# A change to a kernel

A Trainium2 kernel in raw Bass for eight cores. Each change is traced through the code before it is run; then its result is given, and at the end why.

## The inputs

From the reference program:

~~~python
D_MODEL = 1024
BATCH = 4
SEQ = 4096
DEPTH = 1
HEAD_DIM_A = 64
N_HEADS_A = 8
WIDTH_A = N_HEADS_A * HEAD_DIM_A
DILATED_BRANCHES = ((128, 1), (512, 4), (2048, 16))
N_HEADS_B = 8
QK_NOPE_DIM = 64
QK_ROPE_DIM = 32
V_HEAD_DIM = 64
QK_HEAD_DIM_B = QK_NOPE_DIM + QK_ROPE_DIM
Q_LORA_RANK = 768
KV_LORA_RANK = 256
WIDTH_B = N_HEADS_B * V_HEAD_DIM
ROPE_THETA = 10000.0
MIX_WIDTH = WIDTH_A + WIDTH_B
D_FF = 4 * D_MODEL
REL_BUCKETS = 32
REL_MAX_DIST = 2048
Q_BLOCK = 128
EPS = 1e-6
IN_SPLITS = (WIDTH_A, WIDTH_A, WIDTH_A, Q_LORA_RANK, KV_LORA_RANK, QK_ROPE_DIM)
IN_WIDTH = sum(IN_SPLITS)
def setup_inputs(seed: int = 0) -> dict:
    key = jax.random.key(seed)
    ks = jax.random.split(key, 20)
    f32 = jnp.float32
    def nrm(k, shape, fan_in):
        return jax.random.normal(k, shape, f32) * (fan_in ** -0.5)
    def gain(k, n):
        return 1.0 + 0.05 * jax.random.normal(k, (n,), f32)
    x = jax.random.normal(ks[0], (BATCH, SEQ, D_MODEL), f32)
    offset = jax.random.randint(ks[1], (BATCH, 1), 0, 1024, dtype=jnp.int32)
    positions = jnp.arange(SEQ, dtype=jnp.int32)[None, :] + offset
    return {
        "x": x,
        "positions": positions,
        "norm_mix_g": gain(ks[2], D_MODEL),
        "w_in": nrm(ks[3], (D_MODEL, IN_WIDTH), D_MODEL),
        "qnorm_a_g": gain(ks[4], HEAD_DIM_A),
        "knorm_a_g": gain(ks[5], HEAD_DIM_A),
        "rel_bias": 0.5 * jax.random.normal(ks[6], (REL_BUCKETS, N_HEADS_A), f32),
        "cq_norm_g": gain(ks[7], Q_LORA_RANK),
        "ckv_norm_g": gain(ks[8], KV_LORA_RANK),
        "w_uq": nrm(ks[9], (Q_LORA_RANK, N_HEADS_B * QK_HEAD_DIM_B), Q_LORA_RANK),
        "w_ukv": nrm(ks[10], (KV_LORA_RANK, N_HEADS_B * (QK_NOPE_DIM + V_HEAD_DIM)), KV_LORA_RANK),
        "qnorm_b_g": gain(ks[11], QK_HEAD_DIM_B),
        "knorm_b_g": gain(ks[12], QK_HEAD_DIM_B),
        "w_o": nrm(ks[13], (MIX_WIDTH, D_MODEL), MIX_WIDTH),
        "norm_ffn_g": gain(ks[14], D_MODEL),
        "w_ff1": nrm(ks[15], (D_MODEL, D_FF), D_MODEL),
        "w_ff2": nrm(ks[16], (D_FF, D_MODEL), D_FF),
    }
~~~

## The kernel

This version passes the check below. Parts that the changes do not touch are left out, as marked.

~~~python
import math
import contextlib
import numpy as np
import concourse.bass as bass
import concourse.mybir as mybir
from concourse.bass_utils import run_bass_kernel_spmd
F32 = mybir.dt.float32
BF16 = mybir.dt.bfloat16
I32 = mybir.dt.int32
AF = mybir.ActivationFunctionType
ALU = mybir.AluOpType
AXX = mybir.AxisListType.X
S = 4096
D = 1024
NOWN = 2048
EPS = 1e-6
LU = 2304
# ... lines 18 to 24 left out
class Arena:
# ... lines 26 to 34 left out
    def b16(self, n, parts=128):
        off = self.alloc(2 * n)
        return self.ap[0:parts, off // 2: off // 2 + n]
    def f32(self, n, parts=128, dt=F32):
        off = self.alloc(4 * n)
        return self.ap[0:parts, off // 2: off // 2 + 2 * n].bitcast(dt)
# ... lines 41 to 44 left out
    def wait_ge(self, sem, value):
        if value > self.known.get(id(sem), 0):
            self.known[id(sem)] = value
            self.e.wait_ge(sem, value)
def r3(ap, b):
    return ap.rearrange("p (a b) -> p a b", b=b)
class Order:
# ... lines 52 to 57 left out
    def add(self, *step):
        self.steps.append(step)
# ... lines 60 to 71 left out
    def later(self, slots, fn):
        self.due.append((self.slot + slots, fn))
# ... lines 74 to 84 left out
            self.turn()
    def cut(self):
# ... lines 87 to 99 stand in the diff
        return [lambda: x(0), lambda: x(1), lambda: (tr(0), x(2)), lambda: (tr(1), x(3)), lambda: tr(2), lambda: tr(3)]
    def normed(tag, s, t):
        b, u = O.ring("P", PB)
# ... lines 103 to 105 left out
        def stats():
            O.add("st", tag, s, t, b, u, n, O.use(6), O.nth("stg"))
        O.later(2, stats)
    def ck(s, j):
        b, u = O.ring("P", PB)
# ... lines 111 to 161 left out
    def slots(s):
        M = s // 2
# ... lines 164 to 176 left out
        out += [lambda j=j: vb(s, j) for j in range(4)]
        if own:
# ... lines 179 to 184 stand in the diff
    for s in range(8):
        main = slots(s)
# ... lines 187 to 197 left out
def units_a(M):
    out = []
    for i in range(max(0, 4 * M - 8), 4 * M + 4):
        for other in (0, 1):
            if other and i < 4 * M - 7:
                continue
            i0, i1 = max(i, 4 * M), min(i + 8 - other, 4 * M + 3) + 1
            out.append((8 * (i // 4) + 4 * other + i % 4, i0 - 4 * M, i1 - 4 * M, 2 * (i0 - i) + other))
    first = [v for v in out if v[0] == 8 * M]
# ... lines 207 to 213 left out
def order_attention(O, kind, tiles, lag):
    groups = []
    for load, M, h, units in tiles:
        f = O.nth("f")
        for k, unit in enumerate(units):
            groups.append((load, M, h, f, unit, k == 0, k == len(units) - 1))
    g0 = O.so_far("g")
    def score(k):
        load, M, h, f, unit, first, last = groups[k]
        g = O.nth("g")
        if first:
            O.add("ld", load + 1)
        O.add("S", kind, g, load, M, h, unit, first)
    def value(k):
        load, M, h, f, unit, first, last = groups[k]
# ... lines 229 to 240 stand in the diff
            if kind == "a":
                O.add("ma", g0 + k, load, unit)
            elif unit[2]:
                O.add("mb", g0 + k, O.nth("mb"), unit)
        if k >= lag:
            value(k - lag)
        O.turn()
    return O.cut()
def order_ffn(O):
    for i in range(16 + 3):
        if i < 16:
            for half in range(2):
                b, u = O.ring("wo", PB)
                O.add("wo", i, half, b, u)
# ... lines 255 to 268 left out
def build_program():
    nc = bass.Bass("TRN2", target_bir_lowering=False)
    def din(name, shape, dt=F32):
        return nc.dram_tensor(name, list(shape), dt, kind="ExternalInput").ap()
    def scratch(name, shape, dt=BF16):
        return nc.dram_tensor(name, list(shape), dt, kind="Internal").ap()
    xr = din("xr", [S, D])
# ... lines 276 to 291 left out
    out_d = nc.dram_tensor("out", [NOWN, D], F32, kind="ExternalOutput").ap()
    uscr = scratch("uscr", [8, 128, LU])
# ... lines 294 to 300 left out
    h1_d = scratch("h1_d", [NOWN, D], F32)
    rd_d = scratch("rd_d", [32, 1024], F32)
    O = Order()
# ... lines 304 to 311 stand in the diff
        arena_t = es.enter_context(nc.sbuf_tensor("arena", [128, ARENA_BYTES // 2], BF16))
        pairT = [es.enter_context(nc.psum_tensor(f"pp{i}", [128, 1024], F32)) for i in range(4)]
        def sem(name):
            return es.enter_context(nc.semaphore(name))
        pairs = [p[:] for p in pairT]
        ps = [pairs[b // 2][:, (b % 2) * 512:(b % 2) * 512 + 512] for b in range(8)]
        full = [sem(f"full{b}") for b in range(8)]
        free = [sem(f"free{b}") for b in range(8)]
        bar = sem("phase_end")
        con_sp, con_gp, con_ms = sem("con_sp"), sem("con_gp"), sem("con_ms")
        w_ck, w_ka, w_cq, w_ukv_in, w_va, w_uq_in, w_qa = (sem(n) for n in (
            "w_ck", "w_ka", "w_cq", "w_ukv_in", "w_va", "w_uq_in", "w_qa"))
# ... lines 324 to 330 stand in the diff
        ck_ss, ck_ln, ck_rs, kr_raw = sem("ck_ss"), sem("ck_ln"), sem("ck_rs"), sem("kr_raw")
        kr_tmp, kr_rot, krs_out = sem("kr_tmp"), sem("kr_rot"), sem("krs_out")
        stat_free = sem("stat_free")
        kb_sq, kst_done, ssk_ln, rk_done = sem("kb_sq"), sem("kst_done"), sem("ssk_ln"), sem("rk_done")
        va_out = [sem(f"va_out{i}") for i in range(2)]
        vb_out = [sem(f"vb_out{i}") for i in range(2)]
        va_one, vb_one = sem("va_one"), sem("vb_one")
        cq_sq, cqs_done, rq_ln, rq_done = sem("cq_sq"), sem("cqs_done"), sem("rq_ln"), sem("rq_done")
        q_sq, q_tmp, q_rope, q_red, q_ln, q_rs, q_n, qb_out = (sem(n) for n in (
            "q_sq", "q_tmp", "q_rope", "q_red", "q_ln", "q_rs", "q_n", "qb_out"))
        ld_in = [sem(f"ld_in{i}") for i in range(2)]
        s_full, e_done, ma_done, mb_done, pv_done = sem("s_full"), sem("e_done"), sem("ma_done"), sem("mb_done"), sem("pv_done")
        oc_done, den_in, rc_done, rd_out, fm_done = sem("oc_done"), sem("den_in"), sem("rc_done"), sem("rd_out"), sem("fm_done")
        rb_bc = [sem(f"rb_bc{i}") for i in range(2)]
# ... lines 345 to 352 stand in the diff
        o_out = [sem(f"o_out{i}") for i in range(2)]
        A = Arena(arena_t, ARENA_BYTES)
        ident, onesblk, tri = A.b16(128), A.b16(128), A.b16(128)
        gcols = A.f32(32)
        ones1 = A.b16(1)
        gkn, seen = A.f32(1), A.f32(32)
        rkB3 = r3(A.f32(256), 8)
        small = A.f32(16)
        base = A.top
        Wck3 = r3(A.b16(8 * 288), 288)
        Wka3, Wva3, Wqa3 = (r3(A.b16(8 * 512), 512) for _ in range(3))
# ... lines 364 to 370 stand in the diff
        lnv = A.f32(512)
        rstd = [A.f32(512) for _ in range(2)]
# ... lines 373 to 375 left out
        junk_c, junk_r = A.b16(256), A.f32(32)
        ckt3 = r3(A.b16(4 * 256), 256)
        ckT3 = r3(A.b16(2 * 512), 512)
        krw3, krt3 = r3(A.f32(128), 32), r3(A.f32(128), 32)
        krm3 = r3(A.f32(128), 32)
        krr3 = r3(A.b16(128), 32)
        krs = A.b16(512)
        sqk = [A.b16(512) for _ in range(2)]
# ... lines 384 to 386 left out
        VbS = [A.b16(8 * 4 * 65).rearrange("p (h n d) -> p h n d", h=8, n=4, d=65) for _ in range(2)]
        cq3, sqc3 = r3(A.b16(6 * 512), 512), r3(A.b16(6 * 512), 512)
# ... lines 389 to 395 left out
        qn3 = [r3(A.b16(768), 96) for _ in range(2)]
        QbS3 = r3(A.b16(8 * 512, parts=96), 512)
        grow = A.f32(64)
        invf_row = A.f32(16)
        end_p = A.top
# ... lines 401 to 408 stand in the diff
        sin_tm, cos_tm = st.f32(512), st.f32(512)
        pti, ptf = st.f32(32, dt=I32), st.f32(32)
        assert st.top <= trig_end
        A.top = base
        mixA3 = r3(A.b16(4 * 2048), 2048)
        mixB3 = r3(A.b16(4 * 2048), 2048)
        mix_end = A.top
        W13 = r3(A.b16(8 * 4096), 4096)
        Wo = A.b16(8 * 1024)
        Wo3 = r3(Wo, 1024)
        w1_end = A.top
        KV = []
# ... lines 421 to 427 stand in the diff
        rcp = [A.f32(8) for _ in range(2)]
        PA = []
        A.top = mix_end
        for i in range(2):
            PA.append(dict(TT=r3(A.b16(2 * NTT), NTT), K=A.b16(S), Q=A.b16(NOWN), V=r3(A.b16(32 * 130), 130)))
        assert A.top <= w1_end
        A.top = w1_end
        W2lo3, W2hi3 = r3(A.b16(24 * 1024), 1024), r3(Wo, 1024)
        hnT4 = A.b16(4 * 8 * 512).rearrange("p (c k t) -> p c k t", c=4, k=8, t=512)
# ... lines 437 to 442 stand in the diff
        def pe_p(q, e):
            for t in plan_p:
                k = t[0]
                if k == "tt":
                    _, h, n, b, u = t
                    w = min(512, LU - n * 512)
# ... lines 449 to 453 left out
                elif k == "tr":
                    _, n, b, u = t
                    q.wait_ge(con_gp, 48)
                    q.wait_ge(xs_done, n + 1)
                    q.wait_ge(free[b], u)
                    pst = ps[b].bitcast(BF16)
                    for kk in range(8):
                        mm = e.transpose(pst[:, kk * 128:(kk + 1) * 128], xs_p[n % 2][:, kk * 128:(kk + 1) * 128], ident)
                    mm.then_inc(full[b], 1)
                elif k == "ck":
# ... lines 464 to 467 left out
                    for kk in range(8):
                        mm = e.matmul(ps[b][:, 0:288], lhsT=xnT3[s % 2][:, kk, j * 128:(j + 1) * 128], rhs=Wck3[:, kk, :],
                                      start=(kk == 0), stop=(kk == 7))
                    mm.then_inc(full[b], 1)
                elif k == "pj":
# ... lines 473 to 477 left out
                    W = Wka3 if tag == "ka" else Wqa3
                    for kk in range(8):
                        mm = e.matmul(ps[b], lhsT=W[:, kk, ft * 128:(ft + 1) * 128], rhs=xnT3[s % 2][:, kk, :],
# ... lines 481 to 488 left out
                elif k == "va":
# ... lines 490 to 492 left out
                    for kk in range(8):
                        mm = e.matmul(ps[b], lhsT=xnT3[s % 2][:, kk, j * 128:(j + 1) * 128], rhs=Wva3[:, kk, :],
                                      start=(kk == 0), stop=(kk == 7))
                    mm.then_inc(full[b], 1)
                elif k == "cq":
# ... lines 498 to 500 left out
                    for kk in range(8):
                        mm = e.matmul(ps[b], lhsT=Wcq3[:, kk, ft * 128:(ft + 1) * 128], rhs=xnT3[0][:, kk, :],
# ... lines 503 to 515 left out
                elif k == "krt":
# ... lines 517 to 520 left out
                    for j in range(4):
                        mm = e.transpose(pst[0:32, j * 128:(j + 1) * 128], krr3[:, j, :], ident)
                    mm.then_inc(full[b], 1)
                elif k == "kb":
# ... lines 525 to 528 left out
                    for kk in range(2):
                        mm = e.matmul(ps[b], lhsT=Wuk3[:, kk, ft * 128:(ft + 1) * 128], rhs=ckT3[:, kk, :],
                                      start=(kk == 0), stop=(kk == 1))
                    mm.then_inc(full[b], 1)
                elif k == "kst":
# ... lines 534 to 537 left out
                    for j in range(4):
                        mm = e.matmul(ps[7][:, j * 8 + 2 * ft:j * 8 + 2 * ft + 2], lhsT=sqk[n % 2][:, j * 128:(j + 1) * 128],
                                      rhs=onesblk[:, 0:128:64], start=True, stop=True)
                    mm.then_inc(kst_done, 1)
                elif k == "cqs":
# ... lines 543 to 545 left out
                    for j in range(4):
                        for ft in range(6):
                            mm = e.matmul(ps[7][:, j:j + 1], lhsT=sqc3[:, ft, j * 128:(j + 1) * 128], rhs=ones1,
                                          start=(ft == 0), stop=(ft == 5))
                    mm.then_inc(cqs_done, 1)
                elif k == "vb":
                    _, s, j, b, u = t
                    q.wait_ge(free[b], u)
                    for kk in range(2):
                        mm = e.matmul(ps[b], lhsT=ckT3[:, kk, j * 128:(j + 1) * 128], rhs=Wuv3[:, kk, :],
                                      start=(kk == 0), stop=(kk == 1))
                    mm.then_inc(full[b], 1)
                elif k == "qb":
# ... lines 559 to 562 left out
                    for b, u, c0, c1 in ((b1, u1, 0, 480), (b2, u2, 480, 768)):
                        q.wait_ge(free[b], u)
                        for kk in range(6):
                            mm = e.matmul(ps[b][:, 0:c1 - c0], lhsT=cq3[:, kk, j * 128:(j + 1) * 128],
                                          rhs=Wuq3[:, kk, c0:c1], start=(kk == 0), stop=(kk == 5))
                        mm.then_inc(full[b], 1)
                elif k == "qtr":
# ... lines 570 to 574 left out
                    for h in range(8):
                        mm = e.transpose(pst[0:96, h * 128:(h + 1) * 128], qn3[w % 2][:, h, :], ident)
                    mm.then_inc(full[b], 1)
        def pe_attention(q, e, plan):
            for t in plan:
                k = t[0]
                if k == "S":
# ... lines 582 to 621 stand in the diff
                                          rhs=pf[:, lo * 128:hi * 128], start=first, stop=stop)
                    mm.then_inc(pv_done, 1)
        def pe_c(q, e):
            for t in plan_c:
                k = t[0]
                if k == "wo":
                    _, i, half, b, u = t
                    q.wait_ge(wo_in, 32)
                    q.wait_ge(free[b], u)
                    for f in range(8):
                        mixed = (mixA3 if f < 4 else mixB3)[:, f % 4, i * 128:(i + 1) * 128]
                        mm = e.matmul(ps[b], lhsT=mixed, rhs=Wo3[:, f, half * 512:(half + 1) * 512],
                                      start=(f == 0), stop=(f == 7))
                    mm.then_inc(full[b], 1)
                elif k == "htr":
                    _, i, b, u = t
                    q.wait_ge(hs_done, i + 1)
                    q.wait_ge(free[b], u)
                    pst = ps[b].bitcast(BF16)
                    for kk in range(8):
                        mm = e.transpose(pst[:, kk * 128:(kk + 1) * 128], xs_c[i % 2][:, kk * 128:(kk + 1) * 128], ident)
                    mm.then_inc(full[b], 1)
                elif k == "up":
# ... lines 645 to 649 left out
                    for kk in range(8):
                        mm = e.matmul(ps[b], lhsT=W13[:, kk, f * 128:(f + 1) * 128], rhs=hnT4[:, c, kk, :],
                                      start=(kk == 0), stop=(kk == 7))
                    mm.then_inc(full[b], 1)
                elif k == "dn":
                    _, c, j, half, b, u = t
                    q.wait_ge(free[b], u)
                    for f in range(32):
# ... lines 658 to 660 left out
                        mm = e.matmul(ps[b], lhsT=hid3[:, f, j * 128:(j + 1) * 128],
                                      rhs=(W2lo3[:, f, :] if f < 24 else W2hi3[:, f - 24, :])[:, half * 512:(half + 1) * 512],
                                      start=(f == 0), stop=(f == 31))
                    mm.then_inc(full[b], 1)
        def act_p(q, e):
# ... lines 666 to 670 left out
            for t in plan_p:
                k = t[0]
                if k == "tt" and t[2] % 2 == 1:
                    _, h, n, b, u = t
                    q.wait_ge(full[b], u + 1)
                    if h >= 2:
                        q.wait_ge(ust_out[h % 2], 16 * (h // 2))
# ... lines 678 to 688 stand in the diff
                    q.wait_ge(x_ss, n + 1)
                    e.activation(out=ln, in_=ss, func=AF.Ln, scale=1.0 / 1024.0, bias=EPS).then_inc(x_ln, 1)
                    q.wait_ge(x_ln, n + 1)
                    e.activation(out=rs, in_=ln, func=AF.Exp, scale=-0.5).then_inc(x_rs, 1)
                elif k == "sq":
# ... lines 694 to 697 left out
                    e.activation(out=sq_p[n % 2], in_=ps[b], func=AF.Square).then_inc(sq_done, 1)
                elif k == "st":
# ... lines 700 to 707 left out
                elif k == "ck":
# ... lines 709 to 712 left out
                    e.activation(out=junk_c, in_=ps[b][:, 0:256], func=AF.Square, accum_out=ssc[:, n:n + 1]).then_inc(ck_ss, 1)
# ... lines 714 to 769 left out
        def act_attention(q, e, plan):
            for t in plan:
# ... lines 772 to 787 stand in the diff
                if t[0] == "hx":
                    i = t[1]
                    ss, ln, rs = (small[:, 4 * (i % 2) + v:4 * (i % 2) + v + 1] for v in range(3))
                    q.wait_ge(free[wo_bank[i, 1][0]], wo_bank[i, 1][1] + 1)
# ... lines 792 to 798 stand in the diff
                    e.activation(out=rs, in_=ln, func=AF.Exp, scale=-0.5).then_inc(h_rs, 1)
                elif t[0] == "up":
# ... lines 801 to 807 left out
        def dve_trig(q, e):
            at = [0]
            def done(i):
# ... lines 811 to 832 left out
        def dve_p(q, e):
# ... lines 834 to 853 left out
            for t in plan_p:
# ... lines 855 to 898 left out
                elif k == "ctr":
# ... lines 900 to 904 left out
                    for kk in range(2):
                        half = e.tensor_scalar(out=ckT3[:, kk, :], in0=pst[:, kk * 512:(kk + 1) * 512],
# ... lines 907 to 937 left out
                elif k == "qn":
# ... lines 939 to 943 left out
                    e.tensor_tensor(out=qn3[w % 2], in0=qf3[w % 3], in1=rqh.unsqueeze(2).to_broadcast([128, 8, 96]),
                                    op=ALU.mult).then_inc(q_n, 1)
# ... lines 946 to 950 left out
        def dve_attention(q, e, plan):
            for t in plan:
                k = t[0]
                if k == "ma":
                    _, g, load, unit = t
                    n, i0, i1, dist = unit
                    ni = i1 - i0
                    q.wait_ge(e_done, g + 1)
# ... lines 959 to 973 stand in the diff
                    q.wait_ge(rd_out, 16 * (f - 1))
                    e.reciprocal(out=rcp[f % 2], in_=den[f % 2]).then_inc(rc_done, 1)
        def dve_c(q, e):
            for t in plan_c:
                k = t[0]
# ... lines 979 to 986 stand in the diff
                    c, j = i // 4, i % 4
                    q.wait_ge(full[b], u + 1)
                    g3 = gcols[:, G_FFN:G_FFN + 8].unsqueeze(2).to_broadcast([128, 8, 128])
                    e.tensor_tensor(out=hnT4[:, c, :, j * 128:(j + 1) * 128], in0=r3(ps[b].bitcast(BF16), 128), in1=g3,
                                    op=ALU.mult).then_inc(free[b], 1)
                elif k == "up":
# ... lines 993 to 1000 left out
                    e.tensor_tensor(out=hid3[:, f, :], in0=rl[n % 2], in1=rl[n % 2], op=ALU.mult).then_inc(hid_done, 1)
                elif k == "dn":
                    _, c, j, half, b, u = t
# ... lines 1004 to 1006 left out
                    hs = h1t[n % 2][:, half * 512:(half + 1) * 512]
                    e.tensor_tensor(out=hs, in0=ps[b], in1=hs, op=ALU.add).then_inc(free[b], 1)
        def gp_p(q, e):
# ... lines 1010 to 1012 left out
            def w_cols(W3, c0, c1, done):
                e.dma_start(out=W3, in_=w_in[:, c0:c1].rearrange("(k p) c -> p k c", p=128)).then_inc(done, 16)
# ... lines 1015 to 1025 left out
            for t in plan_p:
                k = t[0]
# ... lines 1028 to 1034 stand in the diff
                    n0 = 4 * s
                    q.wait_ge(tab_done, 23)
# ... lines 1037 to 1040 left out
                    e.tensor_tensor(out=krm3, in0=krw3, in1=CAk3[:, n0:n0 + 4, :], op=ALU.mult).then_inc(kr_tmp, 1)
                    e.tensor_tensor(out=krt3[:, :, 0:16], in0=krw3[:, :, 16:32], in1=SBk3[:, n0:n0 + 4, 0:16],
                                    op=ALU.mult).then_inc(kr_tmp, 1)
                    e.tensor_tensor(out=krt3[:, :, 16:32], in0=krw3[:, :, 0:16], in1=SBk3[:, n0:n0 + 4, 16:32],
                                    op=ALU.mult).then_inc(kr_tmp, 1)
# ... lines 1046 to 1059 left out
                elif k == "qb":
# ... lines 1061 to 1066 left out
                    e.tensor_tensor(out=qsq3[w % 2], in0=qf, in1=qf, op=ALU.mult).then_inc(q_sq, 1)
# ... lines 1068 to 1071 left out
                    e.tensor_tensor(out=qm3, in0=qf[:, :, 64:96], in1=ca, op=ALU.mult).then_inc(q_tmp, 1)
                    e.tensor_tensor(out=qt3[:, :, 0:16], in0=qf[:, :, 80:96], in1=sa, op=ALU.mult).then_inc(q_tmp, 1)
                    e.tensor_tensor(out=qt3[:, :, 16:32], in0=qf[:, :, 64:80], in1=sb, op=ALU.mult).then_inc(q_tmp, 1)
                    q.wait_ge(q_tmp, 3 * w + 3)
                    q.wait_ge(q_sq, w + 1)
                    e.tensor_tensor(out=qf[:, :, 64:96], in0=qm3, in1=qt3, op=ALU.add).then_inc(q_rope, 1)
            q.wait_ge(con_gp, 48)
# ... lines 1079 to 1087 stand in the diff
                if kind == "a":
                    dst = mixA3[half * 64:half * 64 + 64, h, M * 512:(M + 1) * 512]
                else:
                    dst = mixB3[(h % 2) * 64:(h % 2) * 64 + 64, h // 2, M * 1024 + half * 512:M * 1024 + (half + 1) * 512]
                q.wait_ge(fm_done, 2 * f + half)
                e.tensor_tensor(out=dst, in0=osb[f % 3][0:64, hc], in1=rbc[f % 2][:, hc], op=ALU.mult).then_inc(fm_done, 1)
# ... lines 1094 to 1100 stand in the diff
                            in_=w_o[:, g * 512:(g + 1) * 512].rearrange("(k p) c -> p k c", p=128)).then_inc(wo_in, 16)
# ... lines 1102 to 1135 stand in the diff
            for dst, src in ((pti, postm_d), (invf_row, invf_d), (gcols, gcols_d), (grow, grow_d)):
                e.dma_start(out=dst, in_=src).then_inc(con_sp, 16)
# ... lines 1138 to 1147 stand in the diff
                        q.wait_ge(free[bb], uu + 1)
                    e.dma_start(out=uscr[h], in_=ust[h % 2]).then_inc(ust_out[h % 2], 16)
                elif k == "st":
# ... lines 1151 to 1188 left out
        def load_tile(q, e, load):
            d = ld_in[load % 2]
            if load < 4:
                P = PA[load % 2]
                e.dma_start(out=P["Q"], in_=qa_d[load]).then_inc(d, 16)
                e.dma_start(out=P["K"], in_=ka_d[load]).then_inc(d, 16)
                for hd in range(2):
                    h = 2 * load + hd
                    e.dma_start(out=P["TT"][:, hd, :],
                                in_=bass.AP(uscr.tensor, h * 128 * LU + 127, [[LU - 1, 128], [1, NTT]])).then_inc(d, 16)
                e.dma_start(out=P["V"], in_=va_d[load]).then_inc(d, 16)
            else:
                M, h = (load - 4) // 8, (load - 4) % 8
                P = KV[load % 2]
                nb = 16 * (M + 1)
                r0 = (h % 2) * 64
                e.dma_start(out=P["Q"], in_=qb_d[h][:, M * 1024:(M + 1) * 1024]).then_inc(d, 16)
                e.dma_start(out=P["K"][0:64, 0:nb * 128], in_=kb_d[h // 2][r0:r0 + 64, 0:nb * 128]).then_inc(d, 16)
                e.dma_start(out=P["K"][64:96, 0:nb * 128], in_=kr_d[:, 0:nb * 128]).then_inc(d, 16)
                e.dma_start(out=P["V"][:, 0:nb, :], in_=vb_d[h][:, 0:nb, :]).then_inc(d, 16)
        def sp_attention(q, e, plan, loads):
            for t in plan:
                k = t[0]
                if k == "ld" and t[1] in loads:
                    load = t[1]
                    if load in (2, 3) or load >= 6:
                        q.wait_ge(pv_done, load_end[load - 2] + 1)
                    if load not in loaded:
                        loaded.add(load)
                        load_tile(q, e, load)
                elif k == "oc":
                    _, kind, f, g = t
                    q.wait_ge(oc_done, f + 1)
                    q.wait_ge(rc_done, f - 1)
                    e.dma_start(out=den[f % 2], in_=osb[f % 3][64:65, :]).then_inc(den_in, 16)
                elif k == "rc":
                    f = t[1]
                    q.wait_ge(rc_done, f + 1)
                    e.dma_start(out=rd_d[f].rearrange("(p c) -> p c", c=8), in_=rcp[f % 2]).then_inc(rd_out, 16)
                    q.wait_ge(rd_out, 16 * (f + 1))
                    q.wait_ge(fm_done, 2 * (f - 1))
                    e.dma_start(out=rbc[f % 2], in_=bass.AP(rd_d.tensor, f * 1024, [[0, 64], [1, 1024]])).then_inc(rb_bc[f % 2], 16)
        loaded = set()
        def sp_a(q, e):
            loaded.add(0)
            load_tile(q, e, 0)
            sp_attention(q, e, plan_a, (1, 2, 3, 4))
        def sp_b(q, e):
            sp_attention(q, e, plan_b, tuple(range(5, 20)))
        def sp_c(q, e):
            for t in plan_c:
# ... lines 1240 to 1261 stand in the diff
                elif k == "os":
                    _, c, j = t
                    n = 4 * c + j
                    for half in range(2):
                        q.wait_ge(free[dn_bank[c, j, half][0]], dn_bank[c, j, half][1] + 1)
                    e.dma_start(out=out_d[n * 128:(n + 1) * 128, :], in_=h1t[n % 2]).then_inc(o_out[n % 2], 16)
# ... lines 1268 to 1270 left out
        every = plan_p + plan_a + plan_b + plan_c
        xT_bank = {t[1]: t[2:4] for t in every if t[0] == "tr"}
        cq_bank = {t[1:3]: t[3:5] for t in every if t[0] == "cq"}
        st_use = {t[6]: t[7] for t in every if t[0] == "st"}
# ... lines 1275 to 1336 left out
    mult = ((oc <= 128).astype(np.float32) + ((oc % 4 == 0) & (oc <= 512)).astype(np.float32)
            + ((oc % 16 == 0) & (oc <= 2048)).astype(np.float32))
    oh = np.zeros((32, LU), np.float32)
    oh[t5_bucket(oc), x] = mult * valid
    tri = (np.arange(128)[None, :] >= np.arange(128)[:, None]).astype(np.float32)
# ... lines 1342 to 1344 left out
    for M in range(4):
# ... lines 1346 to 1366 left out
    oh, tri = static_consts()
# ... lines 1368 to 1381 left out
        m.update(xr=np.concatenate([zx if k < 0 else xb[k] for k in order]),
                 pos_tm=np.ascontiguousarray(np.stack([zp if k < 0 else pb[k] for k in order], axis=1)),
                 seen=np.ascontiguousarray(np.tile(np.array([k >= 0 for k in order], f32)[None, :], (128, 1))))
# ... lines 1385 to 1401 left out
~~~

## The check

Each version is built for the chip and then run in the instruction-level simulator with its race detector on. The run must end, and the outputs must be finite and agree with the reference within bounds. A version can fail by a data race, a semaphore race, a deadlock, NaN or inf, wrong values, a read of memory that it has not written, or a refusal by the build. The simulator fills memory that was never written with NaN and refuses most reads of bytes that still belong to an earlier tile. The race detector takes semaphore waits and drains, with what follows from them, as order. Queue order serves between TensorE's matmuls and transposes, except in the row-tile case below; on another engine it does not order a compute instruction's write after an earlier compute instruction's read, whatever the distance. It also counts as data races, when nothing orders them, two engines on one PSUM bank and 32-partition quadrant, reads included; two matmuls from different row tiles of one tiling mode into one bank and quadrant; and two Pool instructions in which different Q7 cores both read or both write the same 16 partitions, the cores being counted from each operand's start partition. A wait on an engine's compute instruction covers its earlier compute instructions. Most reads of SBUF or PSUM bytes last written under another tensor's name are refused, padding included.

## Change 1, to the kernel above

~~~diff
--- before.py
+++ after.py
@@ -87,13 +87,18 @@
         self.settle()
         done, self.steps = self.steps, []
         return done
+SP3 = (0, 1, 3)
 PB = (0, 1, 2, 3)
 TB = (4, 5)
 def order_proj(O):
+    def norm_and_next(n):
+        O.add("xn", n)
+        if n + 5 < 32:
+            O.add("xl", n + 5)
     def rows(s):
         def x(j):
             O.add("x", 4 * s + j)
-            O.later(2, lambda: O.add("xn", 4 * s + j))
+            O.later(2, lambda: norm_and_next(4 * s + j))
         def tr(j):
             b, u = O.ring("T", TB)
             O.add("tr", 4 * s + j, b, u)
@@ -179,6 +184,8 @@
             for j in range(4):
                 out += [lambda j=j: qb(M, j), lambda j=j: normed("qa", s, j)]
         return out
+    for n in range(5):
+        O.add("xl", n)
     for fn in rows(0):
         fn()
         O.turn()
@@ -229,12 +236,13 @@
         O.add("PV", kind, g0 + k, load, M, h, f, unit, first, last, O.so_far("mb"))
         if last:
             O.add("oc", kind, f, g0 + k)
-            O.later(4, lambda: O.add("rc", f))
-            O.later(8, lambda: O.add("fm", kind, f, M, h))
+            O.later(10, lambda: O.add("rc", f))
+            O.later(18, lambda: O.add("fm", kind, f, M, h))
     score(0)
+    score(1)
     for k in range(len(groups) + lag):
-        if k + 1 < len(groups):
-            score(k + 1)
+        if k + 2 < len(groups):
+            score(k + 2)
         if k < len(groups):
             load, M, h, f, unit, first, last = groups[k]
             O.add("E", kind, g0 + k, h, unit)
@@ -304,8 +312,8 @@
     plan_p = order_proj(O)
     tiles_a = [(4 * 0 + p, M, p, units_a(M)) for p in range(4) for M in range(4)]
     tiles_b = [(4 + 8 * M + h, M, h, units_b(M)) for M in range(2) for h in range(8)]
-    plan_a = order_attention(O, "a", tiles_a, 2)
-    plan_b = order_attention(O, "b", tiles_b, 2)
+    plan_a = order_attention(O, "a", tiles_a, 3)
+    plan_b = order_attention(O, "b", tiles_b, 3)
     plan_c = order_ffn(O)
     NSTG = 6
     with contextlib.ExitStack() as es:
@@ -324,7 +332,7 @@
         rb_in, oh_in, rb_exp, eb_done = sem("rb_in"), sem("oh_in"), sem("rb_exp"), sem("eb_done")
         ust_out, tt_dve, tt_act = [sem(f"ust_out{i}") for i in range(2)], sem("tt_dve"), sem("tt_act")
         prep, trig_done, tab_done = sem("prep"), sem("trig_done"), sem("tab_done")
-        x_in = [sem(f"x_in{i}") for i in range(3)]
+        x_in = [sem(f"x_in{i}") for i in range(5)]
         x_ss, x_ln, x_rs, xs_done = sem("x_ss"), sem("x_ln"), sem("x_rs"), sem("xs_done")
         sq_done, rs_done = sem("sq_done"), sem("rs_done")
         stg_out = [sem(f"stg_out{i}") for i in range(NSTG)]
@@ -345,8 +353,8 @@
         w1_in = [sem(f"w1_in{g}") for g in range(8)]
         w2_in = [sem(f"w2_in{g}") for g in range(8)]
         wo_in = sem("wo_in")
-        hx_in = [sem(f"hx_in{i}") for i in range(2)]
-        hs_out = [sem(f"hs_out{i}") for i in range(2)]
+        hx_in = [sem(f"hx_in{i}") for i in range(6)]
+        hs_out = [sem(f"hs_out{i}") for i in range(6)]
         h_ss, h_ln, h_rs, hs_done = sem("h_ss"), sem("h_ln"), sem("h_rs"), sem("hs_done")
         hid_done = sem("hid_done")
         ho_in = [sem(f"ho_in{i}") for i in range(2)]
@@ -364,7 +372,7 @@
         Wcq3 = r3(A.b16(8 * 768), 768)
         Wuk3, Wuv3 = r3(A.b16(2 * 512), 512), r3(A.b16(2 * 512), 512)
         Wuq3 = r3(A.b16(6 * 768), 768)
-        xbuf = [A.f32(1024) for _ in range(3)]
+        xbuf = [A.f32(1024) for _ in range(5)]
         xs_p = [A.b16(1024) for _ in range(2)]
         xnT3 = [r3(A.b16(8 * 512), 512) for _ in range(2)]
         sq_p = [A.b16(512) for _ in range(2)]
@@ -401,8 +409,8 @@
         st = Arena(arena_t, ARENA_BYTES)
         st.top = end_p
         relb, eb = st.f32(8, parts=32), st.b16(8 * 128, parts=32)
+        ust = [st.b16(LU) for _ in range(2)]
         oh = st.b16(LU, parts=32)
-        ust = [st.b16(LU) for _ in range(2)]
         st.top = trig_at
         ang, nf, rr, tt_ = st.f32(512), st.f32(512), st.f32(512), st.f32(512)
         posi = tt_.bitcast(I32)
@@ -421,7 +429,7 @@
         for i in range(2):
             KV.append(dict(K=A.b16(S, parts=96), Q=A.b16(1024, parts=96),
                            V=r3(A.b16(32 * 65), 65)))
-        pb3 = [r3(A.b16(1024), 512) for _ in range(4)]
+        pb3 = [r3(A.b16(1024), 512) for _ in range(6)]
         osb = [A.f32(1024, parts=65) for _ in range(3)]
         rbc = [A.f32(1024, parts=64) for _ in range(2)]
         den = [A.f32(8) for _ in range(2)]
@@ -437,6 +445,8 @@
         xs_c = [A.b16(1024) for _ in range(2)]
         h1t = [A.f32(1024) for _ in range(2)]
         rl = [t.bitcast(F32) for t in xs_c]
+        late = W2lo3[:, 16:24, :].rearrange("p a b -> p (a b)").bitcast(F32)
+        wt = h1t + [late[:, i * 1024:(i + 1) * 1024] for i in range(4)]
         A.top = base
         hid3 = r3(A.b16(32 * 512), 512)
         assert A.top <= mix_end
@@ -582,40 +592,40 @@
                     _, kind, g, load, M, h, unit, first = t
                     if first:
                         q.wait_ge(ld_in[load % 2], ld_need[load])
-                    q.wait_ge(e_done, g - 1)
+                    q.wait_ge(e_done, g - 2)
                     if kind == "a":
                         n, i0, i1, _ = unit
                         P = PA[load % 2]
                         for hd in range(2):
                             rows = slice(hd * 64, hd * 64 + 64)
-                            mm = e.matmul(pairs[g % 2][:, hd * 512 + i0 * 128:hd * 512 + i1 * 128],
+                            mm = e.matmul(pairs[SP3[g % 3]][:, hd * 512 + i0 * 128:hd * 512 + i1 * 128],
                                           lhsT=P["K"][rows, n * 128:(n + 1) * 128],
                                           rhs=P["Q"][rows, M * 512 + i0 * 128:M * 512 + i1 * 128], start=True, stop=True)
                     else:
                         n, i0, _ = unit
                         P = KV[load % 2]
                         for lo, hi in halves(i0):
-                            mm = e.matmul(pairs[g % 2][:, lo * 128:hi * 128], lhsT=P["K"][:, n * 128:(n + 1) * 128],
+                            mm = e.matmul(pairs[SP3[g % 3]][:, lo * 128:hi * 128], lhsT=P["K"][:, n * 128:(n + 1) * 128],
                                           rhs=P["Q"][:, lo * 128:hi * 128], start=True, stop=True)
                     mm.then_inc(s_full, 1)
                 elif k == "PV":
                     _, kind, g, load, M, h, f, unit, first, last, masks = t
                     if first:
-                        q.wait_ge(oc_done, f - 1)
-                    ot = pairs[2 + f % 2]
+                        q.wait_ge(oc_done, f)
+                    ot = pairs[2]
                     if kind == "a":
                         q.wait_ge(ma_done, g + 1)
                         n, i0, i1, _ = unit
                         for hd in range(2):
                             mm = e.matmul(ot[0:65, hd * 512 + i0 * 128:hd * 512 + i1 * 128],
                                           lhsT=PA[load % 2]["V"][:, n, hd * 65:(hd + 1) * 65],
-                                          rhs=pb3[g % 4][:, hd, i0 * 128:i1 * 128], start=first, stop=last)
+                                          rhs=pb3[g % 6][:, hd, i0 * 128:i1 * 128], start=first, stop=last)
                     else:
                         q.wait_ge(e_done, g + 1)
                         n, i0, _ = unit
                         if unit[2]:
                             q.wait_ge(mb_done, mask_of[g] + 1)
-                        pf = pb3[g % 4].rearrange("p a b -> p (a b)")
+                        pf = pb3[g % 6].rearrange("p a b -> p (a b)")
                         for lo, hi in halves(i0):
                             stop = last or (lo < 4 and n == lo_last[M])
                             mm = e.matmul(ot[0:65, lo * 128:hi * 128], lhsT=KV[load % 2]["V"][:, n, :],
@@ -678,11 +688,11 @@
                     e.activation(out=ust[h % 2][:, n * 512:(n + 1) * 512], in_=ps[b], func=AF.Copy).then_inc(free[b], 1)
                 elif k == "x":
                     n = t[1]
-                    q.wait_ge(x_in[n % 3], 16 * (n // 3 + 1))
+                    q.wait_ge(x_in[n % 5], 16 * (n // 5 + 1))
                     if n >= 2:
                         q.wait_ge(full[xT_bank[n - 2][0]], xT_bank[n - 2][1] + 1)
                     q.wait_ge(xs_done, n - 1)
-                    e.activation(out=xs_p[n % 2], in_=xbuf[n % 3], func=AF.Square, accum_out=small[:, 4 * (n % 2):4 * (n % 2) + 1]).then_inc(x_ss, 1)
+                    e.activation(out=xs_p[n % 2], in_=xbuf[n % 5], func=AF.Square, accum_out=small[:, 4 * (n % 2):4 * (n % 2) + 1]).then_inc(x_ss, 1)
                 elif k == "xn":
                     n = t[1]
                     ss, ln, rs = (small[:, 4 * (n % 2) + i:4 * (n % 2) + i + 1] for i in range(3))
@@ -772,16 +782,16 @@
                 if t[0] == "E":
                     _, kind, g, h, unit = t
                     q.wait_ge(s_full, g + 1)
-                    q.wait_ge(pv_done, g - 3)
+                    q.wait_ge(pv_done, g - 5)
                     if kind == "a":
                         n, i0, i1, _ = unit
                         cols = slice(i0 * 128, i1 * 128)
-                        e.activation(out=pb3[g % 4][:, :, cols], in_=r3(pairs[g % 2], 512)[:, :, cols],
+                        e.activation(out=pb3[g % 6][:, :, cols], in_=r3(pairs[SP3[g % 3]], 512)[:, :, cols],
                                      func=AF.Exp, scale=SCALE_A).then_inc(e_done, 1)
                     else:
                         n, i0, _ = unit
-                        pf = pb3[g % 4].rearrange("p a b -> p (a b)")
-                        e.activation(out=pf[:, i0 * 128:1024], in_=pairs[g % 2][:, i0 * 128:1024],
+                        pf = pb3[g % 6].rearrange("p a b -> p (a b)")
+                        e.activation(out=pf[:, i0 * 128:1024], in_=pairs[SP3[g % 3]][:, i0 * 128:1024],
                                      func=AF.Exp, scale=rkB3[:, n, h:h + 1]).then_inc(e_done, 1)
         def act_c(q, e):
             for t in plan_c:
@@ -792,7 +802,7 @@
                     if i >= 2:
                         q.wait_ge(full[htr_bank[i - 2][0]], htr_bank[i - 2][1] + 1)
                         q.wait_ge(hs_done, i - 1)
-                    e.activation(out=xs_c[i % 2], in_=h1t[i % 2], func=AF.Square, accum_out=ss).then_inc(h_ss, 1)
+                    e.activation(out=xs_c[i % 2], in_=wt[i % 6], func=AF.Square, accum_out=ss).then_inc(h_ss, 1)
                     q.wait_ge(h_ss, i + 1)
                     e.activation(out=ln, in_=ss, func=AF.Ln, scale=1.0 / 1024.0, bias=EPS).then_inc(h_ln, 1)
                     q.wait_ge(h_ln, i + 1)
@@ -959,15 +969,21 @@
                     q.wait_ge(ld_in[load % 2], ld_need[load])
                     t0 = PA[load % 2]["TT"][:, 0, dist * 128:dist * 128 + 128]
                     ttv = bass.AP(t0.tensor, t0.offset, [list(t0.ap[0]), [NTT, 2], [256, ni], [1, 128]])
-                    p0 = pb3[g % 4][:, 0, i0 * 128:i0 * 128 + 128]
+                    p0 = pb3[g % 6][:, 0, i0 * 128:i0 * 128 + 128]
                     pv4 = bass.AP(p0.tensor, p0.offset, [list(p0.ap[0]), [512, 2], [128, ni], [1, 128]])
                     e.tensor_tensor(out=pv4, in0=pv4, in1=ttv, op=ALU.mult).then_inc(ma_done, 1)
+                elif k == "mb":
+                    _, g, m, unit = t
+                    i0 = unit[1]
+                    pv = pb3[g % 6].rearrange("p a b -> p (a b)")[:, i0 * 128:(i0 + 1) * 128]
+                    q.wait_ge(e_done, g + 1)
+                    e.tensor_tensor(out=pv, in0=pv, in1=tri, op=ALU.mult).then_inc(mb_done, 1)
                 elif k == "oc":
                     _, kind, f, g = t
                     q.wait_ge(pv_done, g + 1)
                     q.wait_ge(fm_done, 2 * (f - 2))
                     q.wait_ge(den_in, 16 * (f - 2))
-                    e.tensor_copy(out=osb[f % 3], in_=pairs[2 + f % 2][0:65, :]).then_inc(oc_done, 1)
+                    e.tensor_copy(out=osb[f % 3], in_=pairs[2][0:65, :]).then_inc(oc_done, 1)
                 elif k == "rc":
                     f = t[1]
                     q.wait_ge(den_in, 16 * (f + 1))
@@ -979,8 +995,8 @@
                 if k == "wo":
                     _, i, half, b, u = t
                     q.wait_ge(full[b], u + 1)
-                    q.wait_ge(hx_in[i % 2], 16 * (i // 2 + 1))
-                    hs = h1t[i % 2][:, half * 512:(half + 1) * 512]
+                    q.wait_ge(hx_in[i % 6], 16 * (i // 6 + 1))
+                    hs = wt[i % 6][:, half * 512:(half + 1) * 512]
                     e.tensor_tensor(out=hs, in0=ps[b], in1=hs, op=ALU.add).then_inc(free[b], 1)
                 elif k == "htr":
                     _, i, b, u = t
@@ -1028,7 +1044,7 @@
                 if k == "xn":
                     n = t[1]
                     q.wait_ge(x_rs, n + 1)
-                    e.tensor_scalar(out=xs_p[n % 2], in0=xbuf[n % 3], scalar1=small[:, 4 * (n % 2) + 2:4 * (n % 2) + 3],
+                    e.tensor_scalar(out=xs_p[n % 2], in0=xbuf[n % 5], scalar1=small[:, 4 * (n % 2) + 2:4 * (n % 2) + 3],
                                     scalar2=1.0, op0=ALU.mult, op1=ALU.mult).then_inc(xs_done, 1)
                 elif k == "krope":
                     s = t[1]
@@ -1079,9 +1095,8 @@
             q.wait_ge(oh_in, 16)
             for done, v in ((w_ck, 16), (w_ka, 16), (w_cq, 16), (w_ukv_in, 64), (w_va, 16), (w_uq_in, 16), (w_qa, 16)):
                 q.wait_ge(done, v)
-        def gp_finish(q, e, t, masks):
+        def gp_finish(q, e, t):
             _, kind, f, M, h = t
-            q.wait_ge(mb_done, masks)
             q.wait_ge(rb_bc[f % 2], 16 * (f // 2 + 1))
             for half in range(2):
                 hc = slice(half * 512, (half + 1) * 512)
@@ -1094,7 +1109,7 @@
         def gp_a(q, e):
             for t in plan_a:
                 if t[0] == "fm":
-                    gp_finish(q, e, t, 0)
+                    gp_finish(q, e, t)
         def gp_b(q, e):
             for g in range(2):
                 e.dma_start(out=Wo3[:, :, g * 512:(g + 1) * 512],
@@ -1102,34 +1117,26 @@
             for g in range(8):
                 e.dma_start(out=W13[:, :, g * 512:(g + 1) * 512],
                             in_=w_ff1[:, g * 512:(g + 1) * 512].rearrange("(k p) c -> p k c", p=128)).then_inc(w1_in[g], 16)
-            done, masks = 32, 0
             for t in plan_b:
-                if t[0] == "mb":
-                    _, g, m, unit = t
-                    masks = m + 1
-                    q.wait_ge(fm_done, done)
-                    i0 = unit[1]
-                    pv = pb3[g % 4].rearrange("p a b -> p (a b)")[:, i0 * 128:(i0 + 1) * 128]
-                    q.wait_ge(e_done, g + 1)
-                    e.tensor_tensor(out=pv, in0=pv, in1=tri, op=ALU.mult).then_inc(mb_done, 1)
-                elif t[0] == "fm":
-                    gp_finish(q, e, t, masks)
-                    done += 2
+                if t[0] == "fm":
+                    gp_finish(q, e, t)
         def gp_c(q, e):
             def w2(g):
                 dst = W2lo3[:, g * 4:(g + 1) * 4, :] if g < 6 else W2hi3[:, g * 4 - 24:g * 4 - 20, :]
                 e.dma_start(out=dst, in_=w_ff2[g * 512:(g + 1) * 512, :].rearrange("(f p) c -> p f c", p=128)).then_inc(w2_in[g], 16)
-            for g in range(6):
+            for g in range(4):
                 w2(g)
             for t in plan_c:
                 if t[0] == "hx":
                     i = t[1]
                     q.wait_ge(h_rs, i + 1)
-                    e.tensor_scalar(out=xs_c[i % 2], in0=h1t[i % 2], scalar1=small[:, 4 * (i % 2) + 2:4 * (i % 2) + 3],
+                    e.tensor_scalar(out=xs_c[i % 2], in0=wt[i % 6], scalar1=small[:, 4 * (i % 2) + 2:4 * (i % 2) + 3],
                                     scalar2=1.0, op0=ALU.mult, op1=ALU.mult).then_inc(hs_done, 1)
             for half in range(2):
                 q.wait_ge(full[wo_bank[15, half][0]], wo_bank[15, half][1] + 1)
-            for g in (6, 7):
+            for i in range(6):
+                q.wait_ge(hs_out[i], 16 * len(range(i, 16, 6)))
+            for g in range(4, 8):
                 w2(g)
         def sp_p(q, e):
             e.dma_start(out=relb, in_=relb_d).then_inc(rb_in, 16)
@@ -1138,10 +1145,10 @@
             e.dma_start(out=seen, in_=seen_d).then_inc(con_sp, 16)
             for t in plan_p:
                 k = t[0]
-                if k == "x":
+                if k == "xl":
                     n = t[1]
-                    q.wait_ge(xs_done, n - 2)
-                    e.dma_start(out=xbuf[n % 3], in_=xr[n * 128:(n + 1) * 128, :]).then_inc(x_in[n % 3], 16)
+                    q.wait_ge(xs_done, n - 4)
+                    e.dma_start(out=xbuf[n % 5], in_=xr[n * 128:(n + 1) * 128, :]).then_inc(x_in[n % 5], 16)
                 elif k == "tt" and t[2] == 4:
                     _, h, n, b, u = t
                     for bb, uu in tt_use[h]:
@@ -1240,22 +1247,23 @@
                 k = t[0]
                 if k == "hx":
                     i = t[1]
-                    for v in (0, 1) if i == 0 else (i + 1,):
+                    for v in range(5) if i == 0 else (i + 4,):
                         if v < 16:
-                            if v >= 2:
-                                q.wait_ge(hs_out[v % 2], 16 * (v // 2))
-                                q.wait_ge(hs_done, v - 1)
+                            if v >= 6:
+                                q.wait_ge(hs_out[v % 6], 16 * (v // 6))
+                                q.wait_ge(hs_done, v - 5)
                             row = (v // 4) * 1024 + (v % 4) * 128
-                            e.dma_start(out=h1t[v % 2], in_=xr[row:row + 128, :]).then_inc(hx_in[v % 2], 16)
+                            e.dma_start(out=wt[v % 6], in_=xr[row:row + 128, :]).then_inc(hx_in[v % 6], 16)
                     q.wait_ge(free[wo_bank[i, 0][0]], wo_bank[i, 0][1] + 1)
                     q.wait_ge(free[wo_bank[i, 1][0]], wo_bank[i, 1][1] + 1)
-                    e.dma_start(out=h1_d[i * 128:(i + 1) * 128, :], in_=h1t[i % 2]).then_inc(hs_out[i % 2], 16)
+                    e.dma_start(out=h1_d[i * 128:(i + 1) * 128, :], in_=wt[i % 6]).then_inc(hs_out[i % 6], 16)
                 elif k == "dn" and t[3] == 0:
                     _, c, j, half, b, u = t
                     n = 4 * c + j
                     for v in (0, 1) if n == 0 else (n + 1,):
                         if v < 16:
-                            q.wait_ge(hs_out[v % 2], 128)
+                            for i in range(6):
+                                q.wait_ge(hs_out[i], 16 * len(range(i, 16, 6)))
                             q.wait_ge(hs_done, 16)
                             q.wait_ge(o_out[v % 2], 16 * (v // 2))
                             e.dma_start(out=h1t[v % 2], in_=h1_d[v * 128:(v + 1) * 128, :]).then_inc(ho_in[v % 2], 16)
~~~

### Trace

1. Hunks in order.
- Plan: `xl` steps are split from `x`, five ahead. `rc` moves from +4 to +10 slots, `fm` from +8 to +18. Scores run two ahead, lag 2 becomes 3.
- Semaphores: `x_in` becomes 5, `hx_in` and `hs_out` become 6.
- SBUF: `xbuf` goes from 3 to 5, `ust` and `oh` swap places, `pb3` goes from 4 to 6, and `wt` is `h1t` plus four views of W2lo blocks 16 to 23.
- PSUM: scores use pairs 0, 1, 3 by `SP3[g % 3]`. The PV output is always pair 2.
- ACT, DVE and Pool indices follow. The triangular mask `mb` moves from Pool to DVE, and `gp_finish` loses its mask wait.
- Phase c: W2 groups 4 and 5 load late, and row loads run five ahead.

2. Row loads. Row n goes to `xbuf[n % 5]`, last used by row n-5. `q.wait_ge(xs_done, n - 4)` asks for rows 0 to n-5 normalised. At n=5 that is 1; at n=31 it is 27. The normalising instruction follows the ACT square through x_ss, x_ln and x_rs. `x_in[n % 5]` at 16*(n//5+1) has one load per slot in flight, because the next load of that slot waits on xs_done. `xl` n+5 is placed after `xn` n, so SP meets no cycle. This closes.

3. Space. xbuf adds 8 KiB to phase p. Whether the staging at `end_p` still fits depends on `ARENA_BYTES` and on left-out allocations; no total can be formed. pb3 adds 4 KiB after `w1_end`. From there KV takes 28,800 bytes, pb3 12,288, osb 12,288 and rbc 8,192, about 61.6 KB before the small den and rcp tiles. Phase c takes 48 KiB of W2lo plus 32 KiB of hnT from the same start, so the passing phase c is the larger one.

4. Score banks. S g writes `pairs[SP3[g % 3]]`, read last by E g-3. `q.wait_ge(e_done, g - 2)` covers E 0 to g-3. At g=3 this is 1, pair 0 having been read by E 0. PV and oc use pair 2 only, so no bank is shared with scores. Closed.

5. PV output. The first PV of tile f waits `oc_done >= f`, so tiles 0 to f-1 have been copied out of pair 2. Tile 1 waits for 1. DVE `oc` waits `pv_done >= g+1`. Reader and writer alternate. Closed.

6. `pb3[g % 6]`. E g waits `pv_done >= g-5`, which is PV 0 to g-6. At g=6 that is 1, the earlier user of slot 0. For kind a PV waits `ma_done`. For kind b PV waits `e_done` and, where masked, `mb_done >= mask_of[g] + 1`. The DVE `mb` waits `e_done >= g+1` and multiplies SBUF by `tri`, both legal for that engine.
Does the new lookahead block? Turn k holds S k+2, E k, mask k, PV k-3. S k+2 needs E k-1 or earlier done, and E k needs PV k-6. Both precede in the plan, so there is no cycle.

7. Spacing of tiles, needed for the `rc` and `fm` delays. `units_a(0)`: i = 0 to 3, both values of `other`, 8 units. `units_a(1)`: i = 0 to 7, 16 units. `units_a(2)`: 12 + 11 = 23. `units_a(3)`: i = 4 to 15, with `other` from i=5, 23. `tiles_a` runs M = 0 to 3 inside each p, so f=3 has 23 units and f=4 has 8. One `value` is issued per turn, so oc(4) comes 8 slots after oc(3). With `O.later(10, ... "rc")`, rc(3) comes after oc(4). With the old 4 it came before. The same pattern occurs at f=7/8 and 11/12.

8. Does that order deadlock? DVE oc(4) waits pv_done, fm_done >= 4 and den_in >= 32. fm(1) was due 18 slots after oc(1), and oc(2) lies 23 slots after it. SP oc(4) waits oc_done >= 5 and rc_done >= 3, tiles 0 to 2, already planned. rc(4) needs fm_done >= 6, tile 2. No cycle.

9. Buffers in that order. osb[4 % 3 = 1] was last used by f=1, covered by fm_done >= 4 and den_in >= 32. den[0] was last read by rc(2), covered by rc_done >= 3. rbc is guarded by fm_done. Storage closes.

10. Does the semaphore `den_in` still identify its DMA? SP queue: oc(3) starts `den[1]` with `.then_inc(den_in, 16)`, then oc(4) starts `den[0]` on the same `den_in`. Between the two, SP waits only oc_done >= 5 and rc_done >= 3. oc_done 5 comes from DVE oc(4), whose den_in wait is only 32. Nothing asks for den_in 64 before the second DMA is issued. Both may be in flight.
DVE rc(3) then waits `den_in >= 16 * 4 = 64`. After den(0) to den(2) the value is 48. The missing 16 can come from den(3), den(4) or a mixture. The Trainium skill's DMA page says that two DMAs in flight on one semaphore can satisfy such a wait before the first has landed, and that one issuing queue gives no completion order.
Formerly DVE ran rc(3), with its wait for 64, before oc(4), and SP could not issue den(4) earlier. The delay removed that order. The race follows on the plan itself, whatever the timing.

11. `rd_out` has no such fault: SP waits `rd_out >= 16*(f+1)` before going on. `rb_bc` is split by f % 2, with fm_done before reuse. In plan b `nb = 16 * (M + 1)` suggests at least 16 units a tile, more than 10 slots; `units_b` is left out.

12. Phase c. `wt[v % 6]` reload waits hs_out 16*(v//6) and hs_done v-5, covering v-6. W2 groups 4 and 5 overwrite `late` only after all hs_out counts (48,48,48,48,32,32) and Pool's own hs_done steps, for which `dn` loads wait too. The four views are 4 KiB each in W2lo's last 16 KiB. Closed.

13. Weighing. Row loads, score banks, pb3, masks and W2 staging close. The fault is `den_in`: from f=3 to f=4 two DMAs count on it without order, and the reciprocal's wait for 64 can be met by the wrong one. The stale read of den[1] is the same fault's data side; the ambiguous wait comes first. Space in phase p stays unconfirmed. The forecast is a semaphore race.

Verdict before the run: it fails with a semaphore race (chance of passing: 10 in 100).

### Result

The version failed with a semaphore race.

~~~text
SemaphoreRace: DVE (I-13911) waits for semaphore $193 den_in >= 64, which can be met by SP (I-16195) (incremented it to 64) and also by SP (I-16197) (incremented it to 80): on hardware the wait may pass after either.
~~~

## Trying a fix

Step 10 found this fault: DVE's wait `den_in >= 64` is rc(3)'s, and SP I-16195 and I-16197 are the copies of tiles 3 and 4. SP must see `den_in` at 16 * f before it issues copy f; one wait there also serves the `oc` wait on DVE.

~~~diff
--- before.py
+++ after.py
@@ -1228,4 +1228,5 @@
                     q.wait_ge(oc_done, f + 1)
                     q.wait_ge(rc_done, f - 1)
+                    q.wait_ge(den_in, 16 * f)
                     e.dma_start(out=den[f % 2], in_=osb[f % 3][64:65, :]).then_inc(den_in, 16)
                 elif k == "rc":
~~~

Copy 4 is issued only once `den_in` is 64, so its increment to 80 is ordered after those that rc(3) counts. The same holds for every later tile. SP waits only for its own earlier copy, which needs nothing from SP's later steps, so no cycle arises, and no space is taken. The remaining risk is a second fault in phase b or c that this message hid; the printed guards there close. Chance of passing: 88 in 100.

The patched version failed with a data race.

~~~text
RaceCondition: Single-core race (core 0)
WRITE(arena) without proper synchronization with prior op READ(arena) which is Pool instruction #271, but this WRITE is only synchronized with Pool instructions through #270. The current op is SDMA packets on SWDGE queue 0 (qPoolDynamic) engines 0,1,2,3,4,5,6,7,8,9,10,11,12,13,14,15 (#28 on engine 0).
Prior Instruction I-15747 :  PL TensorScalarPtr out=[dt.bfloat16@arena_set+99424:[[106400, 128], [1, 1024]]] in=[dt.float32@arena_set+37424:[[53200, 128], [1, 1024]], dt.float32@arena_set+546:[[53200, 128], [1, 1]], 1] op0=AluOpType.mult reverse0=False op1=AluOpType.mult reverse1=False apply_transpose=False is_tensor_scalar_addr=False is_scalar_tensor_tensor=False is_tensor_tensor_scan=False negate_second_output=False  update:S[hs_done]++1
[cut]
~~~

### A second try, on top of the first

The first fault is gone: the message now names data, and a fault that it hid shows. Pool #271 is `hx`'s `tensor_scalar`. Its input at 37424 is byte 149,696, which is 49,152 below its output `xs_c[0]` at 198,848: 32 KiB of `hnT4` and 16 KiB of `late`. So it reads `late`'s start, `wt[2]`. Rows 2, 8 and 14 use that slot; #270 as the last ordered read fits row 13, as ACT's row 15 waits only for `hs_done` 14. The write on Pool's DMA queue is then `w2(4)`, over blocks 16 to 19. The added `hs_out` waits order SP's stores, which do not wait for Pool's read. Step 12 counted Pool's own steps as order, but queue order does not cover them. Row 15 in `wt[3]` lies equally open. A wait for `hs_done` 16 before groups 4 to 7 covers both.

~~~diff
--- before.py
+++ after.py
@@ -1137,4 +1137,5 @@
             for i in range(6):
                 q.wait_ge(hs_out[i], 16 * len(range(i, 16, 6)))
+            q.wait_ge(hs_done, 16)
             for g in range(4, 8):
                 w2(g)
~~~

`hs_done` reaches 16 only when Pool has finished all 16 rows, and each follows ACT's square of that row; `hs_out` covers the stores. So every access to `late` precedes groups 4 and 5. The increments come from Pool instructions already issued, none follow 16, and SP makes the same wait before its `dn` loads, so no deadlock or ambiguous count arises. No space changes. What remains is a later fault in the feed-forward part, some of which is left out. Chance of passing: 88 in 100.

The patched version passed the check.

The run confirms both waits, though not on a chip. They cure both faults. `q.wait_ge(den_in, 16 * f)` gives up the overlap of neighbouring `den` copies and holds SP's later steps; the `hs_done` wait delays groups 4 to 7 until Pool's last row. The first forecast's "the printed guards there close" is false: in phase c Pool's reads of `late` had no such guard, as the second message shows.

## Why change 1 failed

Two rules decide. A DMA counts on its semaphore as its engines finish, so a wait identifies a copy only if each later copy's increment is ordered after the wait, or after the increments that the wait counts. The hazard is in the Trainium skill's DMA page and in the first message. The passing kernel had the first order; the patch makes the second. In the passing kernel `rc(3)` preceded `oc(4)` on DVE, so SP's `oc_done >= 5` implied that 64 had been awaited. By that page a chip can be harmed too: the reciprocal may read `den[1]` stale.

The second is the check's: outside TensorE, queue order does not put a write after an earlier compute instruction's read. The passing kernel had no rows in W2lo, so `gp_c` could load its six groups there at once. The change put rows into `late` and moved groups 4 and 5 behind `hs_out`, which does not count Pool's own reads.

The trace in hindsight. The forecast was right, by the right cause. Steps 7 and 10 decided it.

Step 12 is false where it says that W2 groups 4 and 5 overwrite `late` only after all hs_out counts "and Pool's own hs_done steps". `gp_c` incremented `hs_done` but did not wait for it before `w2(4)`. SP's last reload asks only `hs_done >= 10`. Step 13's "W2 staging close" falls with it. The second run showed this race, and the patched version closes it.

Step 1's "row loads run five ahead" in phase c is off by one: after the first five loads, `(i + 4,)` runs four ahead. Step 3's open space doubt is settled: the program built.

To carry over. When a consumer step is delayed in a plan, compare the delay with the shortest distance between producers, and check whether two DMAs can then be in flight on one counted semaphore. When DMAs reuse a buffer that the same engine's compute read, look for a wait that covers that compute's completion, or an explicit drain.
